# A change to a kernel

A Trainium2 kernel in raw Bass. Each change is traced through the code before it is run; then its result is given, and at the end why.

## The inputs

From the reference program:

~~~python
D_MODEL = 1024
BATCH = 1
SEQ = 512
DEPTH = 1
HG_HEADS = 4
HG_HEAD_K = 128
HG_HEAD_V = 128
HG_KEY = HG_HEADS * HG_HEAD_K
HG_VAL = HG_HEADS * HG_HEAD_V
GLA_HEADS = 4
GLA_HEAD_K = 64
GLA_HEAD_V = 128
GLA_KEY = GLA_HEADS * GLA_HEAD_K
GLA_VAL = GLA_HEADS * GLA_HEAD_V
GLA_GATE_RANK = 16
GLA_GATE_NORMALIZER = 16.0
MIX_WIDTH = HG_VAL + GLA_VAL
IN_SPLITS = (HG_KEY, HG_KEY, HG_VAL, HG_VAL, GLA_KEY, GLA_KEY, GLA_VAL, GLA_GATE_RANK, GLA_VAL)
IN_WIDTH = sum(IN_SPLITS)
CHUNK = 64
PEER_HEADS = 8
PEER_N_KEYS = 128
PEER_N_EXPERTS = PEER_N_KEYS * PEER_N_KEYS
PEER_QUERY_DIM = 256
PEER_HALF = PEER_QUERY_DIM // 2
PEER_TOPK = 16
PEER_BLOCK = 128
EPS = 1e-6
D_MIX = D_MODEL
HEAD_DIM = 64
RET_WIDTH = D_MIX // 2
SB_WIDTH = D_MIX - RET_WIDTH
N_RET_HEADS = RET_WIDTH // HEAD_DIM
N_SB_HEADS = SB_WIDTH // HEAD_DIM
RET_CHUNK = 128
SB_BLOCK = 128
ROPE_BASE = 10000.0
IN_COLS = 4 * RET_WIDTH + 3 * SB_WIDTH
N_KEYS = 128
N_EXPERTS = N_KEYS * N_KEYS
def setup_inputs(seed=0):
    out = dict(first_inputs(seed))
    for name, value in second_inputs(seed + 1).items():
        if name != "x":
            out[name + "_2"] = value
    return out
def setup_inputs(seed=0):
    import zlib
    import numpy as np
    out = dict(_drawn_inputs(seed))
    spreads = {}
    factors = {'hg_lower_logits': 3.486,
     'hg_norm_g': 2.736,
     'sb_q_gain_2': 2.977,
     'sb_k_gain_2': 3.081,
     'gla_norm_g': 3.164,
     'norm2_g': 2.691}
    for name, (base, spread) in spreads.items():
        noise = np.random.default_rng([zlib.crc32(name.encode()), seed]).standard_normal(out[name].shape)
        drawn = base * np.exp(spread * noise) if base else spread * noise
        out[name] = __import__('jax').numpy.asarray(drawn.astype(out[name].dtype))
    for name, factor in factors.items():
        out[name] = (out[name] * factor).astype(out[name].dtype)
    return out
~~~

## The kernel

This version passes the check below. Parts that the changes do not touch are left out, as marked.

~~~python
from contextlib import ExitStack
import numpy as np
import concourse.bass as bass
from concourse import mybir
F32 = mybir.dt.float32
BF16 = mybir.dt.bfloat16
U32 = mybir.dt.uint32
I32 = mybir.dt.int32
ALU = mybir.AluOpType
ACT = mybir.ActivationFunctionType
AX_X = mybir.AxisListType.X
P = 128
D = 1024
KC = D // P
SEQ = 512
NT = SEQ // P
SEC = 512
CHUNK = 64
EPS = 1e-6
NH, TOPK, NKEY = 8, 16, 128
SLOTS = NH * TOPK
GATHERED = (0, 1)
# ... lines 23 to 39 left out
EARLY_HEADS = 6
GROUPS = SLOTS // RING
IN_TILE = (64, 32, 16, 8, 4, 2, 1)
# ... lines 43 to 48 stand in the diff
def constants():
    j, i = np.meshgrid(np.arange(P), np.arange(P), indexing="ij")
    levels = [((j // s) % 2 == 0) & (i // s == j // s + 1) for s in IN_TILE] + [i == j]
    rel = np.arange(SEQ)[None, :] - np.arange(P)[:, None]
# ... lines 53 to 71 left out
    return sum(by_scalar(a, b) for a in range(QUARTERS) for b in range(BATCHES)) * layer \
# ... lines 73 to 96 left out
def unit_table():
    short = [FIRST_UNITS + (e + 1) * SHORT_UNITS // (EARLY - AHEAD) for e in range(EARLY - AHEAD)]
    done, table = 0.0, []
# ... lines 100 to 113 left out
CHUNKS = 7 * NT
# ... lines 115 to 122 left out
def bank_of(n):
    return 0 if ALONE <= n < CHUNKS else n % 2
def uses(b, n):
    return sum(bank_of(m) == b for m in range(n))
# ... lines 127 to 132 left out
        self.eng, self.sem, self.n = eng, sem, 0
# ... lines 134 to 141 left out
    def next(self, sem, by=1):
        self.n[sem.name] = self.n.get(sem.name, 0) + by
        self.eng.wait_ge(sem, self.n[sem.name])
def build(nc, a, out, mod_dram, x_dram, two_pi):
    with ExitStack() as ctx:
        def sb(name, cols, dt=F32):
            return ctx.enter_context(nc.sbuf_tensor(name, [P, cols], dt))[:, :]
        def sem(name):
            return ctx.enter_context(nc.semaphore(name))
        psum = ctx.enter_context(nc.psum_tensor("psum", [P, 8 * 512], F32))[:, :]
        ps = [psum[:, n * 512:(n + 1) * 512] for n in range(8)]
        x = sb("x", NT * D).rearrange("p (t d) -> p t d", t=NT)
        hn = sb("hn", NT * D).rearrange("p (t d) -> p t d", t=NT)
        hT_ = sb("hT", NT * D)
        hT = hT_.rearrange("p (k n) -> p k n", k=KC)
        w_ = sb("w", 2 * KC * SEC)
        wsec = [w_[:, s * KC * SEC:(s + 1) * KC * SEC].rearrange("p (k n) -> p k n", k=KC) for s in range(2)]
        big = sb("big", 64 * 256)
        wsec.append(big[:, 48 * 256:64 * 256].rearrange("p (k n) -> p k n", k=KC))
        modm = sb("mod", 6 * D)
        mod = modm.rearrange("p (r d) -> p r d", r=6)
        rows = sb("rows", 3 * D).rearrange("p (r d) -> p r d", r=3)
        tmp = sb("tmp", 12 * 256 + 128)
        srow = sb("srow", 1024)
# ... lines 166 to 171 stand in the diff
        qT = part(big, 0, 12).rearrange("p (g n) -> p g n", g=6)
        kT = part(big, 12, 12).rearrange("p (g n) -> p g n", g=6)
        cum = part(big, 24, 12).rearrange("p (g n) -> p g n", g=6)
        v1 = part(big, 36, 16).rearrange("p (m t n) -> p m t n", m=2, t=NT)
# ... lines 176 to 182 stand in the diff
        w_low = rows[:, 2, 0:KC * 16].rearrange("p (k n) -> p k n", k=KC)
        w_up = rows[0:16, 2, 256:512]
        tot = part(small, 0, 0.1875)
        offs = part(rows[:, 2, :], 2, 0.5625).rearrange("p (l g c) -> p l g c", l=3, g=6)
        among, causal = lev_[:, 0:7 * P].bitcast(I32), lev_[:, 7 * P:8 * P]
        keysT = part(big, 32, 8).rearrange("p (m n) -> p m n", m=16)
        qst = [part(big, 40 + 2 * b, 2) for b in range(2)]
        hn_, x_ = [v.rearrange("p t d -> p (t d)") for v in (hn, x)]
# ... lines 191 to 235 left out
        g_part_ = part(tmp, 5, 1.5, BF16)
        g_part = g_part_.rearrange("p (r t) -> p r t", r=3)
        gate = part(tmp, 6.5, 2)
# ... lines 239 to 244 stand in the diff
        dec = [part(big, 56 + 2 * b, 2) for b in range(2)]
        sin = part(big, 60, 0.5).rearrange("p (t n) -> p t n", t=NT)
        nsin = part(big, 60.5, 0.5).rearrange("p (t n) -> p t n", t=NT)
        cos = part(big, 61, 0.5).rearrange("p (t n) -> p t n", t=NT)
        ang = part(big, 61.5, 0.5).rearrange("p (t n) -> p t n", t=NT)
        turn = part(big, 62, 0.5).rearrange("p (t n) -> p t n", t=NT)
        rt = [part(tmp, 2 * n, 2) for n in range(2)]
        sq = part(tmp, 4, 2)
# ... lines 253 to 259 stand in the diff
        stick_sq = [part(tmp, 8 + b, 1) for b in range(2)]
        ss_sticks = small[:, 160:192]
        pos = small[:, 200:204].bitcast(I32)
# ... lines 263 to 265 left out
        ss = small[:, 0:32]
# ... lines 267 to 269 left out
        nt_ = small[:, 128:160]
        a8, g8, c8 = [[small[:, n + RING * b:n + RING * (b + 1)] for b in range(2)] for n in (160, 168, 176)]
        ccol = sb("ccol", 64)
        lb = sb("lb", 64)
        lb3 = lb[:, 0:24].rearrange("p (r h) -> p r h", r=6)
# ... lines 275 to 281 stand in the diff
        bp = [part(big, 9.5, 0.5, U32)] + [part(top_, 2 + 0.5 * (b % 2), 0.5, U32) for b in (0, 1, 0)]
        gT = part(top_, 3, 1)
# ... lines 284 to 290 stand in the diff
        def ada_bank(n):
            return ps[1] if n == ADA_LAST else ps[7]
        ones = sb("ones", P)
# ... lines 294 to 302 left out
        row_in = sem("rows_landed")
        w_landed = [sem(f"w_landed{s}") for s in range(3)]
        dec_in = [sem(f"decay_landed{s}") for s in range(2)]
# ... lines 306 to 309 left out
        pj_free = [sem(f"projection_read{b}") for b in range(2)]
        tr_done = sem("transposed")
        tr_free = [sem(f"transposed_read{b}") for b in range(2)]
        src_ready = sem("to_transpose")
        ss_done = sem("squares_ready")
        heads_summed = sem("squares_of_head_summed")
# ... lines 316 to 318 left out
        dve_to_act = sem("dve_to_act")
# ... lines 320 to 327 left out
        pv_done = sem("values_summed")
        pv_used = sem("values_read")
# ... lines 330 to 336 left out
        u_free, v_free = sem("u_slots_free"), sem("v_slots_free")
# ... lines 338 to 342 left out
        mod_in, gate_in = sem("modulation_landed"), sem("last_gate_landed")
        z_done = sem("sticks_scored")
# ... lines 345 to 347 left out
        ar_done = sem("stick_logs_summed")
        w_exp = sem("weights_raised")
        w_added = sem("own_logs_added")
# ... lines 351 to 356 stand in the diff
        picks_copied = sem("dense_picks_copied")
        x_stored, x_back, gathered_x_back = sem("x_stored"), sem("x_back"), sem("gathered_x_back")
        ub_in = [sem(f"u_block_landed{b}") for b in range(UV)]
# ... lines 360 to 375 left out
        for first in (9, 26):
            slot_of[first:first + 8] = [(2, 1 - slot_of[first - 1], slot_of[first - 1])[n % 3] for n in range(8)]
        def tr_bank(n):
            return ps[(6 if 24 <= n < 28 else 2) + n % 2]
# ... lines 380 to 389 left out
        def _(sp):
# ... lines 391 to 407 left out
            def set_x_aside(layer):
                sp.wait_ge(src_ready, 12 if layer == 0 else 40)
                for t in range(NT):
                    sp.dma_start(x_dram[t * P:(t + 1) * P, :], x[:, t, :]).then_inc(x_stored, 16)
            def expert_blocks(layer):
                for e in range(UV, EARLY + UV):
                    first_block(layer, e)
                for e in range(NKEY):
# ... lines 416 to 428 left out
                    if layer == 0 and e in MOD_BACK:
                        r = MOD_BACK[e]
                        sp.wait_ge(blk_done, NKEY)
                        sp.wait_ge(top_ready, len(GATHERED))
                        row = a["norm1_gain_2"] if r == 5 else mod_dram[0, r * D:(r + 1) * D]
                        sp.dma_start(mod[:, r, :], row.partition_broadcast(P)).then_inc(first_in, 16)
            for t in range(NT):
                sp.dma_start(x[:, t, :], a["x"][t * P:(t + 1) * P, :]).then_inc(x_in, 16)
            sp.dma_start(rows[:, 0, :], a["norm1_g"].partition_broadcast(P)).then_inc(gain_in, 16)
# ... lines 438 to 453 left out
            sp.dma_start(srow[:, 0:128], a["hg_norm_g"].partition_broadcast(P)).then_inc(cst_in, 16)
            sp.dma_start(srow[:, 128:256], a["gla_norm_g"].partition_broadcast(P)).then_inc(cst_in, 16)
# ... lines 456 to 466 left out
            sp.wait_ge(src_ready, NT)
# ... lines 468 to 476 left out
            sp.dma_start(rows[:, 1, :], a["norm2_g"].partition_broadcast(P)).then_inc(row_in, 16)
            for n in range(5, 8):
                load_section(n)
            sp.wait_ge(pv_done, 7)
            for t in range(2):
                sp.dma_start(x[:, t, :], a["x"][t * P:(t + 1) * P, :]).then_inc(x_again[0], 16)
            sp.wait_ge(pv_done, 8)
# ... lines 484 to 486 left out
            sp.wait_ge(pv_used, 8)
# ... lines 488 to 490 left out
            sp.dma_start(rows[:, 2, :], a["norm_f_g"].partition_broadcast(P)).then_inc(keys_in, 16)
# ... lines 492 to 500 left out
            sp.wait_ge(u_free, len(GATHERED) * SLOTS)
            load_section(17)
            sp.wait_ge(v_free, len(GATHERED) * SLOTS)
            load_section(18)
            sp.wait_ge(blk_summed, NKEY)
            sp.dma_start(rows[:, 1, :], a["norm2_gain_2"].partition_broadcast(P)).then_inc(row_in, 16)
            sp.dma_start(srow[:, 0:512], a["ret_norm_gain_2"].partition_broadcast(P)).then_inc(row_in, 16)
            sp.dma_start(srow[:, 512:576], a["sb_q_gain_2"].partition_broadcast(P)).then_inc(row_in, 16)
            sp.dma_start(srow[:, 576:640], a["sb_k_gain_2"].partition_broadcast(P)).then_inc(row_in, 16)
            sp.dma_start(srow[:, 640:704], a["sb_out_gain_2"].partition_broadcast(P)).then_inc(row_in, 16)
            sp.dma_start(lev_[:, 0:3 * P], a["c_sticks"]).then_inc(row_in, 16)
            sp.wait_ge(src_ready, 16)
            sp.dma_start(rows[:, 2, :], mod_dram[0, 5 * D:].partition_broadcast(P)).then_inc(gate_in, 16)
            for n in range(19, 24):
                load_section(n)
            for h in range(8):
                if h >= 2:
                    sp.wait_ge(wt_ready, NT * (h - 1))
                else:
                    sp.wait_ge(blk_ready, NKEY)
                sp.dma_start(dec[h % 2], a["c_decay"][h]).then_inc(dec_in[h % 2], 16)
                if h == 1:
# ... lines 523 to 530 stand in the diff
            load_section(28)
            set_x_aside(1)
            for e in range(UV):
# ... lines 534 to 541 left out
            for n, t in enumerate(DENSE):
                for c in range(2):
                    cs = slice(c * SEC, (c + 1) * SEC)
                    sp.wait_ge(out_ready, len(GATHERED) + 2 * n + c + 1)
                    sp.dma_start(out[t * P:(t + 1) * P, cs], x[:, t, cs]).then_inc(out_done, 16)
            sp.wait_ge(out_done, 16 * (len(GATHERED) + 2 * len(DENSE)))
        @block.tensor
        def _(pe):
            seen = Seen(pe)
            n_out, n_tr, n_sec = [0], [0], [0]
            def next_bank():
# ... lines 553 to 555 left out
                if uses(b, n):
                    pe.wait_ge(pj_free[b], uses(b, n))
# ... lines 558 to 570 left out
            def transpose4(blocks):
                n = n_tr[0]
                n_tr[0] += 1
                if n >= 2:
                    pe.wait_ge(tr_free[n % 2], n // 2)
                for b, s in enumerate(blocks):
                    last = nc.tensor.transpose(tr_bank(n)[:, b * P:(b + 1) * P], s, ident)
                last.then_inc(tr_done, 1)
            def transposes_read():
                for b in range(2):
                    pe.wait_ge(tr_free[b], (n_tr[0] + 1 - b) // 2)
# ... lines 582 to 589 left out
            def mixed_to_queries():
                base = n_tr[0] // 2
# ... lines 592 to 602 left out
                def turned_so_far(tiles):
                    for b in range(2):
                        pe.wait_ge(tr_free[b], base + tiles)
# ... lines 606 to 786 left out
            def values(h, st, v_of, width, first=False, bank=ps[0]):
                if not first:
                    seen.next(pv_used)
                for t in range(NT):
                    for j in range(t + 1):
                        last = nc.tensor.matmul(bank[:, t * width:(t + 1) * width], st[:, j, t * P:(t + 1) * P], v_of(j),
                                                start=j == 0, stop=j == t)
                last.then_inc(pv_done, 1)
# ... lines 795 to 801 left out
            full, heads = slice(0, P), [slice(0, 64), slice(64, P)]
            of_group = [(g, full) for g in range(4)] + [(4 + n // 2, heads[n % 2]) for n in range(4)]
            pe.wait_ge(pj_free[1], uses(1, ALONE))
# ... lines 805 to 872 left out
            project_and_turn(behind_first=turn_one)
            project_and_turn(behind_first=turn_one)
            project_tokens(behind_first=turn_one)
# ... lines 876 to 909 stand in the diff
                    if m >= 2:
# ... lines 911 to 920 stand in the diff
                        sums = key_sums[h % 2][:, 0, :] if j == 1 else key_sums[h % 2][:, 1:3, :]
                        last = nc.tensor.matmul(bank[:, 2 * P:SEQ - j * P], sticks[:, 1, :], sums, start=False, stop=True)
# ... lines 923 to 928 stand in the diff
            queries(1)
            first_experts(1)
            dense_experts(1)
        @block.scalar
        def _(act):
            seen, step, steps, root_step = Seen(act), Chain(act, c_act), Chain(act, c_spread), Chain(act, c_root)
            n_out, n_tr = [0], [0]
# ... lines 936 to 942 left out
            def turned(dst):
                n = n_tr[0]
                n_tr[0] += 1
                act.wait_ge(tr_done, n + 1)
                nc.scalar.activation(dst, tr_bank(n).rearrange("p (c n) -> p c n", c=4), ACT.Copy).then_inc(tr_free[n % 2], 1)
            def turned_keys(t):
                n = n_tr[0]
                n_tr[0] += 1
                act.wait_ge(tr_done, n + 1)
                bank = tr_bank(n).rearrange("p (c n) -> p c n", c=4)
                nc.scalar.activation(skT[0:64, :, t * P:(t + 1) * P], bank[0:64], ACT.Copy)
                nc.scalar.activation(sk_odd[64:P, :, t * P:(t + 1) * P], bank[64:P], ACT.Copy).then_inc(tr_free[n % 2], 1)
# ... lines 955 to 964 left out
            def squares(t):
                nc.scalar.activation(hn[:, t, :], x[:, t, :], ACT.Square, accum_out=ss[:, t:t + 1]).then_inc(ss_done, 1)
            def head_out(h, width, at, done, square=None, summed=0, of=ps[0]):
                act.wait_ge(pv_done, done)
                bank = of[:, 0:NT * width].rearrange("p (t n) -> p t n", t=NT)
                last = nc.scalar.activation(hn[:, :, at + h * width:at + (h + 1) * width], bank, ACT.Copy)
                if square is not None:
                    if summed:
                        act.wait_ge(heads_summed, summed)
                    last = nc.scalar.activation(square.rearrange("p (t n) -> p t n", t=NT), bank, ACT.Square)
                last.then_inc(pv_used, 1)
# ... lines 976 to 986 left out
            def take(i):
# ... lines 988 to 995 left out
                elif s == 3:
                    dst = qT[:, 4 + c, :] if c < 2 else kT[:, 2 + c, :]
# ... lines 998 to 1005 left out
            def modulation(n):
# ... lines 1007 to 1011 left out
                nc.scalar.activation(mod_row, ada_bank(n)[0:1, :], ACT.Copy).then_inc(ada_copied, 1)
# ... lines 1013 to 1028 left out
            for i in range(ALONE + 2):
                take(i)
                if i == 1:
                    seen.next(low_done)
                    nc.scalar.activation(glow, ps[4][0:16, :], ACT.Copy).then_inc(low_copied, 1)
# ... lines 1034 to 1048 left out
            for h in range(8):
                act.wait_ge(far_done, h + 1)
                if h >= 2:
                    act.wait_ge(pv_done, h - 1)
                st = near[h % 2]
                nc.scalar.activation(st[:, 0:2, 256:512], ps[2].rearrange("p (j n) -> p j n", j=2), ACT.Copy)
                nc.scalar.activation(st[:, 0, P:2 * P], ps[3][:, 0:P], ACT.Copy)
                nc.scalar.activation(st[:, 2, 3 * P:4 * P], ps[3][:, P:2 * P], ACT.Copy).then_inc(far_copied, 1)
                if h == 0:
                    modulation(ADA_LAST)
                g = {0: 1, 1: 2, 2: 3, 3: 4, 5: 5}.get(h, 0)
                if h == 6:
# ... lines 1061 to 1066 stand in the diff
                    take(i)
                if g:
                    exponentials(g, 2)
                if h >= 1:
                    head_out(h - 1, P, 0, h, wide_sq, h - 1, ps[1])
# ... lines 1072 to 1076 left out
            def mixed_to_queries(layer):
                def tile_squares(t, outputs=2):
                    skip(outputs)
                    for b in range(2):
                        act.wait_ge(pj_free[b], uses(b, n_out[0]))
# ... lines 1082 to 1098 left out
            act.wait_ge(pv_used, 8)
            mixed_to_queries(0)
            def queries(layer):
                for m in range(33):
                    if m < 32:
# ... lines 1104 to 1106 left out
                        nc.scalar.activation(qst[m % 2][:, 0:2 * P], bank[:, 0:2 * P], ACT.Copy).then_inc(free, 1)
# ... lines 1108 to 1123 left out
            def copy_picks(layer, n):
# ... lines 1125 to 1128 left out
                nc.scalar.activation(gT[:, cols], ps[6 + n][:, 2 * P:3 * P], ACT.Copy).then_inc(picks_copied, 1)
            def block_gelu(layer, e):
# ... lines 1131 to 1134 left out
                nc.scalar.activation(zg(e), ps[4 + e % 2][:, 0:ND], ACT.Gelu).then_inc(blk_gelu, 1)
# ... lines 1136 to 1146 left out
            def copy_gates(layer, q, m):
# ... lines 1148 to 1150 left out
                nc.scalar.activation(gates[q % 2][:, :, 2 * m:2 * m + 2, :],
                                     ps[6 + m % 2].rearrange("p (j i a) -> p a j i", a=QA, i=8), ACT.Copy).then_inc(ga_copied, 1)
# ... lines 1153 to 1217 left out
            def tile_out(dst, t):
                bank, free = projected()
                nc.scalar.activation(dst[:, t, :], bank, ACT.Copy).then_inc(free, 1)
# ... lines 1221 to 1250 left out
            def turned_queries(t):
                turned(sqT[:, :, t * P:(t + 1) * P])
            for turned_heads in (turned_queries, turned_keys):
                for t in range(NT):
                    bank, free = projected()
                    nc.scalar.activation(sq, bank, ACT.Square).then_inc(ss_done, 1)
                    root(8)
# ... lines 1258 to 1299 stand in the diff
            dense_acts(1)
        @block.vector
        def _(dve):
            seen, step, chosen = Seen(dve), Chain(dve, c_dve), Chain(dve, c_top)
            picks, spreads = Chain(dve, c_picks), Chain(dve, c_first)
            n_out = [0]
            tt, ts, stt = nc.vector.tensor_tensor, nc.vector.tensor_scalar, nc.vector.scalar_tensor_tensor
            def spread(v, shape):
                while len(v.shape) < len(shape):
                    v = v.unsqueeze(len(v.shape))
                return v.to_broadcast(shape)
# ... lines 1311 to 1318 left out
            def rstd(n, count, at=0, sums=ss):
                c = slice(at, at + n)
                ts(var[:, c], sums[:, c], 1.0 / count, EPS, ALU.mult, ALU.add).then_inc(var_ready, 1)
# ... lines 1322 to 1327 left out
            def normed_tile(t, gain, shift=None):
# ... lines 1329 to 1332 left out
                last.then_inc(src_ready, 1)
# ... lines 1334 to 1338 left out
            nc.vector.memset(ones, 1.0).then_inc(dve_to_act, 1)
            for t in (2, 3):
                dve.wait_ge(x_in, 16 * NT)
                nc.vector.tensor_tensor_reduce(out=hn[:, t, :], in0=x[:, t, :], in1=x[:, t, :], scale=1.0, scalar=0.0,
                                               op0=ALU.mult, op1=ALU.add, accum_out=ss[:, t:t + 1]).then_inc(ss_done, 1)
# ... lines 1344 to 1350 left out
            tt(lb3[:, 1, :], lb3[:, 1, :], lb3[:, 2, :], ALU.subtract).then_inc(dve_to_act, 1)
# ... lines 1352 to 1373 left out
            def forget(c):
                n = NT + c
                dve.wait_ge(pj_free[n % 2], uses(n % 2, n + 1))
                step(ts(cum[:, c, :], kT[:, c, :], lb3[:, 5, c:c + 1], lb3[:, 4, c:c + 1], ALU.mult, ALU.add))
                ts(kT[:, c, :], cum[:, c, :], -1.0, 1.0, ALU.mult, ALU.add).then_inc(dve_to_act, 1)
# ... lines 1379 to 1484 left out
            def by_head(v, n, width):
                return v.rearrange("p (h n) -> p h n", n=width), [P, n, width]
# ... lines 1487 to 1786 left out
            def add_rows(layer, g):
# ... lines 1788 to 1794 left out
                for b in range(RING):
# ... lines 1796 to 1802 left out
                    last.then_inc(v_free, 1)
                    dve.wait_ge(v_free, n + 1)
# ... lines 1805 to 1826 left out
            def rotated(t):
                nonlocal n_rt
                bank, free, count = projected()
                if n_rt >= 2:
                    dve.wait_ge(tr_done, 32 + n_rt - 1)
                if n_rt:
                    dve.wait_ge(src_ready, 4 * NT + n_rt)
# ... lines 1834 to 1841 left out
                tt(r, r, t3, ALU.add).then_inc(src_ready, 1)
            skip(2 * NT)
            dve.wait_ge(row_in, 16 * 7)
            step(ts(srow[:, 512:576], srow[:, 512:576], 64 ** -0.5, None, ALU.mult))
            step(nc.vector.tensor_copy(ident16, ident))
            ts(later_keys, sticks[:, 2, :], 2.0 ** 100, -2.0 ** 100, ALU.mult, ALU.add).then_inc(later_ready, 1)
            for m in range(2):
                for t in range(NT):
# ... lines 1850 to 1853 left out
                    if n_rt >= 2:
                        dve.wait_ge(tr_done, 32 + n_rt - 1)
                    dve.wait_ge(src_ready, 4 * NT + n_rt)
                    r = rt[n_rt % 2]
                    n_rt += 1
                    r3, shape = by_head(r, 8, 64)
                    tt(r3, by_head(bank, 8, 64)[0], spread(rs[:, 0:8], shape), ALU.mult).then_inc(free, 1)
                    dve.wait_ge(free, count)
                    g = srow[:, 512 + 64 * m:576 + 64 * m].unsqueeze(1).to_broadcast(shape)
                    tt(r3, r3, g, ALU.mult).then_inc(src_ready, 1)
            for m in range(2):
# ... lines 1865 to 1910 stand in the diff
                    wd = SEQ - j * P
# ... lines 1912 to 1919 stand in the diff
                        stick_squares(m // NT - 2)
                if n < STICKS:
                    h, j = n // NT, NT - 1 - n % NT
                    wd = SEQ - j * P
                    dve.wait_ge(ln_ready, n + 1)
                    if j == NT - 1:
# ... lines 1926 to 1939 stand in the diff
                step(tt(sh, sh, spread(rs[:, 8 * t:8 * t + 8], sshape), ALU.mult))
                tt(sh, sh, srow[:, 640:704].unsqueeze(1).to_broadcast(sshape), ALU.mult).then_inc(src_ready, 1)
            for t, s in OUT_ORDER:
                bank, free, count = projected()
                cs = slice(s * SEC, (s + 1) * SEC)
                step(tt(t3, bank, mod[:, 2, cs], ALU.mult))
# ... lines 1946 to 1953 left out
        def _(pool):
# ... lines 1955 to 1965 left out
            for layer in range(2):
                for n in range(4 * GROUPS):
                    kind, g = unit(n)
                    t, at = g // GROUPS, layer * 2 * GROUPS + g
                    if kind == "u":
                        pool.wait_ge(top_ready, layer * len(GATHERED) + t + 1)
                        fetch(layer_u[layer], ur, u_in, u_free, at, t, g % GROUPS)
# ... lines 1973 to 1993 stand in the diff
           "w_out_2", "peer_w_query_2", "peer_down_2", "peer_up_2"]
def kernel(**inputs):
# ... lines 1996 to 2017 left out
~~~

## The check

Each version is built for the chip and then run in the instruction-level simulator with its race detector on. The run must end, and the outputs must be finite and agree with the reference within bounds. A version can fail by a data race, a semaphore race, a deadlock, NaN or inf, wrong values, a read of memory that it has not written, or a refusal by the build. The simulator fills memory that was never written with NaN and refuses most reads of bytes that still belong to an earlier tile.

## Change 1, to the kernel above

~~~diff
--- before.py
+++ after.py
@@ -43,6 +43,7 @@
 NLEV = len(IN_TILE) + 1
 LOOK = 2
 STICKS = 8 * NT
+AHEAD_HEADS = 3
 NEG = -3.0e38
 TWO_PI = 6.283185307179586
 ROUND = 12582912.0
@@ -166,6 +167,7 @@
         lev_ = sb("levels", NLEV * P)
         ident = sb("ident", P)
         small = sb("small", 256)
+        top_ = sb("chosen", 1024)
         def part(base, at_kib, kib, dt=F32):
             v = base[:, int(at_kib * 256):int((at_kib + kib) * 256)]
             return v if dt == F32 else v.bitcast(dt)
@@ -176,7 +178,6 @@
         sg1 = modm[:, 0:4096].rearrange("p (m t n) -> p m t n", m=2, t=NT)
         NQK = len(IN_TILE) + 2
         qk = [part(big, 52 + 2 * n, 2) for n in range(6)] + [modm[:, 4096 + 512 * n:4608 + 512 * n] for n in range(3)]
-        st1 = [hT_[:, b * 2048:(b + 1) * 2048].rearrange("p (j n) -> p j n", j=NT) for b in range(2)]
         ex = [part(tmp, 2 * n, 2) for n in range(3)]
         reset = part(tmp, 10, 2)
         glow = srow[0:16, 512:1024]
@@ -239,6 +240,7 @@
         y = ysum = part(tmp, 8.5, 4)
         rqT, rkT, sqT, skT = [part(big, 8 * n, 8).rearrange("p (g n) -> p g n", g=4) for n in range(4)]
         sk_odd = part(modm, 0, 8).rearrange("p (g n) -> p g n", g=4)
+        rk_odd = [v.rearrange("p (g n) -> p g n", g=2) for v in (rows[:, 0, :], part(modm, 20, 4))]
         rv = part(big, 32, 8).rearrange("p (t n) -> p t n", t=NT)
         sv = part(big, 40, 8).rearrange("p (t n) -> p t n", t=NT)
         rg = part(big, 48, 8).rearrange("p (t n) -> p t n", t=NT)
@@ -253,7 +255,12 @@
         t3 = part(tmp, 6, 2)
         ab = [part(tmp, 2 * n, 2) for n in range(LOOK + 2)]
         z_bank = [ps[1], ps[4], ps[5]]
-        stay = [part(big, 8 * n, 8).rearrange("p (j n) -> p j n", j=NT) for n in range(2)]
+        def triangle(base, at):
+            widths = [SEQ - j * P for j in range(NT)]
+            return [base[:, at + sum(widths[:j]):at + sum(widths[:j + 1])] for j in range(NT)]
+        stay = [triangle(w_, 1280 * n) for n in range(2)]
+        weights = [triangle(hT_, 1280 * n) for n in range(2)]
+        ret = [triangle(hT_, 2560), [top_[:, 0:512], top_[:, 512:896], w_[:, 3328:3584], w_[:, 3584:3712]]]
         wide_sq = part(tmp, 10, 2)
         near = [x_[:, b * 2048:(b + 1) * 2048].rearrange("p (j n) -> p j n", j=NT) for b in range(2)]
         ada_w = [v.rearrange("p (k n) -> p k n", k=2) for v in (x[:, 0, :], x[:, 1, :], x[:, 2, :], rows[:, 0, :], rows[:, 1, :])]
@@ -275,7 +282,6 @@
         bg = lb[:, 32:34]
         keyno = sb("key_numbers", P)
         keyno16 = sb("key_numbers_16", P // 2).bitcast(BF16)
-        top_ = sb("chosen", 1024)
         ia = [part(top_, 0, 0.5), part(big, 46, 0.5)]
         ib = [part(top_, 0.5, 0.5), part(big, 46.5, 0.5)]
         bv = [part(big, 9, 0.5)] + [part(top_, 1 + 0.5 * (b % 2), 0.5) for b in (0, 1, 0)]
@@ -284,7 +290,7 @@
         y_dense = [psum[:, n * D:(n + 1) * D] for n in range(len(DENSE))]
         sticks = lev_[:, 0:3 * P].rearrange("p (m n) -> p m n", m=3)
         later_keys, ident16 = [lev_[:, 3 * P + n * P // 2:3 * P + (n + 1) * P // 2].bitcast(BF16) for n in range(2)]
-        key_sums = [part(rows[:, 0, :], 2 * n, 1.5).rearrange("p (m n) -> p m n", m=3) for n in range(2)]
+        key_sums = [part(w_, 10 + 1.5 * n, 1.5).rearrange("p (m n) -> p m n", m=3) for n in range(2)]
         ada_b = [part(tmp, 6 + 2 * b, 2) for b in range(2)]
         ada_sum = [part(top_, 2 * b, 2) for b in range(2)] + [x[:, 3, b * SEC:(b + 1) * SEC] for b in range(2)]
         mod_row = srow[0:1, 512:1024]
@@ -351,6 +357,8 @@
         wt_ready = sem("weights_ready")
         later_ready = sem("later_keys_ready")
         others_zeroed = sem("rows_of_other_head_zeroed")
+        ret_scored, ret_done, ret_used = sem("retention_scored"), sem("retention_values_summed"), sem("retention_values_read")
+        ret_summed, rg_ready = sem("squares_of_retention_summed"), sem("gate_times_gain_ready")
         keys_added = sem("stays_of_later_tiles_added")
         picks_ready = sem("dense_picks_ready")
         picks_turned = sem("dense_picks_turned")
@@ -523,8 +531,9 @@
                     sp.wait_ge(pj_done, outputs_through(22) + 1)
                     sp.dma_start(modm[:, 2 * D:5 * D], mod_dram[0, 2 * D:5 * D].partition_broadcast(P)).then_inc(mod_in, 16)
             load_section(24)
+            sp.wait_ge(ar_done, STICKS)
             load_section(25)
-            sp.wait_ge(pv_used, 8 + 16)
+            sp.wait_ge(pv_used, 8 + 8)
             load_section(26)
             sp.dma_start(keysT, layer_keys[1].rearrange("d (m n) -> d m n", m=16)).then_inc(keys_in, 16)
             load_section(27)
@@ -876,34 +885,52 @@
             transposes_read()
             for b in range(2):
                 pe.wait_ge(pj_free[b], uses(b, n_out[0]))
-            for h in range(8):
-                prt = heads[h % 2]
+            def head_values(bank, st, v_of, done):
+                for t in range(NT):
+                    for j in range(t + 1):
+                        last = nc.tensor.matmul(bank[:, t * 64:(t + 1) * 64], st[j][:, (t - j) * P:(t - j + 1) * P], v_of(j),
+                                                start=j == 0, stop=j == t)
+                last.then_inc(done, 1)
+            def ret_score(h, j):
+                n = h * NT + j
+                if n >= 2:
+                    pe.wait_ge(wt_ready, n - 1)
+                keys = rk_odd[h // 4][:, h // 2 % 2, :] if h % 2 else rkT[:, h // 2, :]
+                nc.tensor.matmul(ps[2 + n % 2][:, 0:SEQ - j * P], keys[:, j * P:(j + 1) * P], rqT[:, h // 2, j * P:SEQ],
+                                 start=True, stop=True).then_inc(ret_scored, 1)
+            def ret_values(h):
+                pe.wait_ge(wt_ready, (h + 1) * NT)
+                if h:
+                    pe.wait_ge(ret_used, h)
+                if h > AHEAD_HEADS:
+                    pe.wait_ge(pv_used, 8 + h - AHEAD_HEADS)
+                head_values(ps[0][:, 256:512], ret[h % 2], lambda j: rv[:, j, h * 64:(h + 1) * 64], ret_done)
+            pe.wait_ge(others_zeroed, 3)
+            for h in range(AHEAD_HEADS):
                 for j in range(NT):
-                    n = h * NT + j
-                    if n >= 4:
-                        pe.wait_ge(wt_ready, n - 3)
-                    nc.tensor.matmul(ps[4 + n % 4][:, 0:SEQ - j * P], rkT[prt, h // 2, j * P:(j + 1) * P],
-                                     rqT[prt, h // 2, j * P:SEQ], start=True, stop=True).then_inc(z_done, 1)
-                if h >= 1:
-                    pe.wait_ge(wt_ready, h * NT)
-                    values(h - 1, st1[(h - 1) % 2], lambda j: rv[:, j, (h - 1) * 64:h * 64], 64, first=h == 1)
-            pe.wait_ge(wt_ready, 8 * NT)
-            values(7, st1[1], lambda j: rv[:, j, 448:512], 64)
+                    ret_score(h, j)
+                if h:
+                    ret_values(h - 1)
             pe.wait_ge(later_ready, 1)
-            pe.wait_ge(others_zeroed, 2)
+            pe.wait_ge(others_zeroed, 5)
             def score(h, j, bank):
                 nc.tensor.matmul(bank[:, 0:SEQ - j * P], (skT, sk_odd)[h % 2][:, h // 2, j * P:(j + 1) * P],
                                  sqT[:, h // 2, j * P:SEQ], start=True, stop=False)
                 return nc.tensor.matmul(bank[:, 0:P], ident16, later_keys, start=False, stop=True)
             def stick_values(h):
                 pe.wait_ge(w_exp, NT * (h + 1))
-                values(8 + h, st1[h % 2], lambda i: sv[:, i, h * 64:(h + 1) * 64], 64, False)
+                if h:
+                    seen.next(pv_used)
+                pe.wait_ge(ret_used, min(8, AHEAD_HEADS + h + 1))
+                head_values(ps[0][:, 0:256], weights[h % 2], lambda i: sv[:, i, h * 64:(h + 1) * 64], pv_done)
             for n in range(STICKS + LOOK):
                 if n < STICKS:
                     h, j = n // NT, NT - 1 - n % NT
                     if n > LOOK:
                         pe.wait_ge(z_used, n - LOOK)
                     score(h, j, z_bank[n % (LOOK + 1)]).then_inc(z_done, 1)
+                if AHEAD_HEADS * NT + n < 8 * NT:
+                    ret_score(AHEAD_HEADS + n // NT, n % NT)
                 m = n - LOOK
                 if m >= 0:
                     h, j = m // NT, NT - 1 - m % NT
@@ -911,10 +938,9 @@
                         pe.wait_ge(w_added, m - 1)
                     bank = ps[6 + m % 2]
                     pe.wait_ge(sp_ready, m + 1)
-                    last = nc.tensor.matmul(bank[:, 0:SEQ - j * P], sticks[:, 0, :], stay[h % 2][:, j, j * P:SEQ],
-                                            start=True, stop=j == NT - 1)
+                    last = nc.tensor.matmul(bank[:, 0:SEQ - j * P], sticks[:, 0, :], stay[h % 2][j], start=True, stop=j == NT - 1)
                     if j < NT - 1:
-                        last = nc.tensor.matmul(bank[:, P:2 * P], sticks[:, 1, :], stay[h % 2][:, j + 1, (j + 1) * P:(j + 2) * P],
+                        last = nc.tensor.matmul(bank[:, P:2 * P], sticks[:, 1, :], stay[h % 2][j + 1][:, 0:P],
                                                 start=False, stop=j == NT - 2)
                     if j < NT - 2:
                         pe.wait_ge(keys_added, 2 * h + NT - 2 - j)
@@ -923,6 +949,8 @@
                     last.then_inc(ar_done, 1)
                     if h and j == NT - 2:
                         stick_values(h - 1)
+                if n % NT == 1 and AHEAD_HEADS - 1 + n // NT < 8:
+                    ret_values(AHEAD_HEADS - 1 + n // NT)
             stick_values(7)
             seen.next(pv_used)
             mixed_to_queries()
@@ -1061,6 +1089,7 @@
                     act.wait_ge(pj_free[0], uses(0, 6 * NT))
                     for c in range(NT):
                         nc.scalar.activation(sg1[:, 0, c, :], sg1[:, 0, c, :], ACT.Silu)
+                    nc.scalar.preload_act_table_set("natural_log_exp_and_others")
                 if g:
                     exponentials(g, 5)
                 for i in chunks_of_head(h)[:1]:
@@ -1258,42 +1287,58 @@
                     if t:
                         turned_heads(t - 1)
                 turned_heads(3)
-            for dst in (rqT, rkT):
-                for t in range(NT):
-                    turned(dst[:, :, t * P:(t + 1) * P])
+            for t in range(NT):
+                turned(rqT[:, :, t * P:(t + 1) * P])
+            for t in range(NT):
+                n = n_tr[0]
+                n_tr[0] += 1
+                act.wait_ge(tr_done, n + 1)
+                bank = tr_bank(n).rearrange("p (c n) -> p c n", c=4)
+                nc.scalar.activation(rkT[0:64, :, t * P:(t + 1) * P], bank[0:64], ACT.Copy)
+                nc.scalar.activation(rk_odd[0][64:P, :, t * P:(t + 1) * P], bank[64:P, 0:2], ACT.Copy)
+                nc.scalar.activation(rk_odd[1][64:P, :, t * P:(t + 1) * P], bank[64:P, 2:4], ACT.Copy).then_inc(tr_free[n % 2], 1)
             skip(2 * NT)
             for t in range(NT):
                 bank, free = projected()
                 nc.scalar.activation(rg[:, t, :], bank, ACT.Silu).then_inc(free, 1)
-            for h in range(8):
-                head_out(h, 64, 0, 8 + h + 1)
             nc.scalar.preload_act_table_set("natural_log_exp_and_others")
+            def ret_out(h):
+                act.wait_ge(ret_done, h + 1)
+                nc.scalar.activation(hn[:, :, h * 64:(h + 1) * 64], ps[0][:, 256:512].rearrange("p (t n) -> p t n", t=NT), ACT.Copy)\
+                    .then_inc(ret_used, 1)
+            for h in range(AHEAD_HEADS - 1):
+                ret_out(h)
             for n in range(STICKS + LOOK):
                 if n < STICKS:
                     wd = SEQ - (NT - 1 - n % NT) * P
                     z, l = z_bank[n % (LOOK + 1)][:, 0:wd], ab[n % (LOOK + 2)][:, 0:wd]
-                    act.wait_ge(z_done, STICKS + n + 1)
+                    act.wait_ge(z_done, n + 1)
                     if n >= LOOK + 2:
                         act.wait_ge(w_added, n - LOOK - 1)
                     step(nc.scalar.activation(l, z, ACT.Abs))
                     step(nc.scalar.activation(l, l, ACT.Exp, scale=-1.0))
                     nc.scalar.activation(l, l, ACT.Ln, bias=1.0).then_inc(ln_ready, 1)
-                if n in (2, 5, 8, 11):
+                if n in (1, 8, 16, 24):
+                    p = n // 8
                     seen.next(dve_to_act)
-                    act.wait_ge(heads_summed, 8 + n // 3)
-                    nc.scalar.activation(wide_sq, hn[:, n // 3, 0:512], ACT.Square).then_inc(ss_done, 1)
-                if n == 14:
+                    if p:
+                        act.wait_ge(ret_summed, p)
+                    nc.scalar.activation(wide_sq.rearrange("p (t n) -> p t n", t=NT), hn[:, :, p * P:(p + 1) * P], ACT.Square)\
+                        .then_inc(ss_done, 1)
+                if n == 26:
                     root(8 * NT)
                 m = n - LOOK
                 if m >= 0:
                     h, j = m // NT, NT - 1 - m % NT
                     act.wait_ge(w_added, m + 1)
-                    w = st1[h % 2][:, j, j * P:SEQ]
+                    w = weights[h % 2][j]
                     nc.scalar.activation(w, w, ACT.Exp).then_inc(w_exp, 1)
-                    if j == 0 and h >= 1:
-                        head_out(h - 1, 64, 512, 8 + 8 + h, stick_sq[(h - 1) % 2], 8 + 4 + h - 2 if h >= 3 else 0)
-            head_out(7, 64, 512, 8 + 8 + 8, stick_sq[1], 8 + 4 + 6)
-            act.wait_ge(pv_used, 8 + 16)
+                    if j == 1 and h >= 1:
+                        head_out(h - 1, 64, 512, 8 + h, stick_sq[(h - 1) % 2], 8 + h - 2 if h >= 3 else 0)
+                if n % NT == 2 and AHEAD_HEADS - 1 + n // NT < 8:
+                    ret_out(AHEAD_HEADS - 1 + n // NT)
+            head_out(7, 64, 512, 8 + 8, stick_sq[1], 8 + 6)
+            act.wait_ge(pv_used, 8 + 8)
             mixed_to_queries(1)
             queries(1)
             first_acts(1)
@@ -1865,46 +1910,50 @@
                 for t in range(NT):
                     rotated(t)
             skip(NT)
-            for h in range(8):
-                if h == 3:
-                    dve.wait_ge(mod_in, 16)
-                    step(stt(rows[:, 1, :], mod[:, 4, :], 1.0, rows[:, 1, :], ALU.add, ALU.mult))
-                dve.wait_ge(dec_in[h % 2], 16 * (h // 2 + 1))
-                if h >= 2:
-                    dve.wait_ge(pv_done, 8 + h - 1)
+            def ret_weights(h, j):
+                n = h * NT + j
+                if j == 0:
+                    dve.wait_ge(dec_in[h % 2], 16 * (h // 2 + 1))
+                    if h >= 2:
+                        dve.wait_ge(ret_done, h - 1)
+                dve.wait_ge(ret_scored, n + 1)
+                wd = SEQ - j * P
+                tt(ret[h % 2][j], ps[2 + n % 2][:, 0:wd], dec[h % 2][:, 0:wd], ALU.mult).then_inc(wt_ready, 1)
+            for h in range(AHEAD_HEADS):
                 for j in range(NT):
-                    n = h * NT + j
-                    dve.wait_ge(z_done, n + 1)
-                    wd = SEQ - j * P
-                    tt(st1[h % 2][:, j, j * P:SEQ], ps[4 + n % 4][:, 0:wd], dec[h % 2][:, 0:wd], ALU.mult).then_inc(wt_ready, 1)
-            def centred(t):
-                rv_, rshape = by_head(hn[:, t, 0:512], 8, 64)
-                mean = nt_[:, 0:8]
-                step(nc.vector.tensor_reduce(mean, rv_, AX_X, ALU.add))
-                step(ts(mean, mean, 1.0 / 64, None, ALU.mult))
-                tt(rv_, rv_, spread(mean, rshape), ALU.subtract).then_inc(dve_to_act, 1)
-                step(tt(rg[:, t, :], rg[:, t, :], srow[:, 0:512], ALU.mult))
+                    ret_weights(h, j)
+            def centred(p):
+                pair = hn[:, :, p * P:(p + 1) * P].rearrange("p t (h n) -> p t h n", n=64)
+                mean = nt_[:, 0:8].rearrange("p (t h) -> p t h", h=2)
+                dve.wait_ge(ret_used, 2 * p + 2)
+                step(nc.vector.tensor_reduce(mean, pair, AX_X, ALU.add))
+                step(ts(nt_[:, 0:8], nt_[:, 0:8], 1.0 / 64, None, ALU.mult))
+                tt(pair, pair, mean.unsqueeze(3).to_broadcast([P, NT, 2, 64]), ALU.subtract).then_inc(dve_to_act, 1)
             def gated(t):
                 rv_, rshape = by_head(hn[:, t, 0:512], 8, 64)
                 step(tt(rv_, rv_, spread(rs[:, 8 * t:8 * t + 8], rshape), ALU.mult))
+                dve.wait_ge(rg_ready, t + 1)
                 step(tt(hn[:, t, 0:512], hn[:, t, 0:512], rg[:, t, :], ALU.mult))
             def stick_squares(h):
-                dve.wait_ge(pv_used, 8 + 8 + h + 1)
+                dve.wait_ge(pv_used, 8 + h + 1)
                 nc.vector.tensor_reduce(ss_sticks.rearrange("p (t h) -> p t h", t=NT)[:, :, h],
                                         stick_sq[h % 2].rearrange("p (t n) -> p t n", t=NT), AX_X, ALU.add).then_inc(heads_summed, 1)
             for n in range(STICKS + LOOK + 1):
-                if n in (1, 4, 7, 10):
-                    dve.wait_ge(pv_used, 8 + 8)
-                    centred(n // 3)
-                if n in (3, 6, 9, 12):
+                if n in (1, 7, 15, 23):
+                    centred((n + 1) // 8)
+                if n in (2, 9, 17, 25):
+                    p = n // 8
                     seen.next(ss_done)
-                    t = n // 3 - 1
-                    nc.vector.tensor_reduce(ss[:, 8 * t:8 * t + 8], by_head(wide_sq, 8, 64)[0], AX_X, ALU.add).then_inc(heads_summed, 1)
-                if n == 15:
-                    dve.wait_ge(heads_summed, 8 + NT)
+                    nc.vector.tensor_reduce(ss.rearrange("p (t h) -> p t h", t=NT)[:, :, 2 * p:2 * p + 2],
+                                            wide_sq.rearrange("p (t h n) -> p t h n", t=NT, n=64), AX_X, ALU.add).then_inc(ret_summed, 1)
+                if n == 13:
+                    dve.wait_ge(mod_in, 16)
+                    step(stt(rows[:, 1, :], mod[:, 4, :], 1.0, rows[:, 1, :], ALU.add, ALU.mult))
+                if n == 27:
+                    dve.wait_ge(ret_summed, 4)
                     rstd(8 * NT, 64)
-                if n in (16, 18, 20, 22):
-                    gated(n // 2 - 8)
+                if n in (28, 29, 30, 31):
+                    gated(n - 28)
                 m = n - LOOK
                 if 0 <= m < STICKS:
                     h, j = m // NT, NT - 1 - m % NT
@@ -1912,8 +1961,8 @@
                     dve.wait_ge(ar_done, m + 1)
                     dve.wait_ge(z_used, m + 1)
                     if j == NT - 1:
-                        dve.wait_ge(pv_done, 8 + 8 + h - 1)
-                    tt(st1[h % 2][:, j, j * P:SEQ], ps[6 + m % 2][:, 0:wd], ab[m % (LOOK + 2)][:, 0:wd], ALU.add).then_inc(w_added, 1)
+                        dve.wait_ge(pv_done, 8 + h - 1)
+                    tt(weights[h % 2][j], ps[6 + m % 2][:, 0:wd], ab[m % (LOOK + 2)][:, 0:wd], ALU.add).then_inc(w_added, 1)
                 m = n - LOOK - 1
                 if m >= 0:
                     if m % NT == 1 and m // NT >= 2:
@@ -1926,14 +1975,16 @@
                         if h >= 2:
                             dve.wait_ge(ar_done, NT * (h - 1))
                         else:
-                            dve.wait_ge(z_done, STICKS + 1)
-                    sv_ = stay[h % 2][:, j, j * P:SEQ]
+                            dve.wait_ge(z_done, 1)
+                    sv_ = stay[h % 2][j]
                     z, l = z_bank[n % (LOOK + 1)][:, 0:wd], ab[n % (LOOK + 2)][:, 0:wd]
                     stt(sv_, z, 0.0, l, ALU.max, ALU.add).then_inc(sp_ready, 1)
                     stt(l, z, 0.0, l, ALU.min, ALU.subtract).then_inc(z_used, 1)
+                if AHEAD_HEADS * NT + n < 8 * NT:
+                    ret_weights(AHEAD_HEADS + n // NT, n % NT)
             stick_squares(6)
             stick_squares(7)
-            dve.wait_ge(heads_summed, 8 + NT + 8)
+            dve.wait_ge(heads_summed, 8 + 8)
             rstd(8 * NT, 64, 0, ss_sticks)
             for t in TURNS:
                 sh, sshape = by_head(hn[:, t, 512:1024], 8, 64)
@@ -1973,21 +2024,31 @@
                     else:
                         fetch(layer_v[layer], vr, v_in, v_free, at, t, g % GROUPS)
                 if layer == 0:
+                    pool.wait_ge(v_free, len(GATHERED) * SLOTS)
+                    nc.gpsimd.memset(rkT[64:P], 0.0).then_inc(others_zeroed, 1)
                     pool.wait_ge(blk_summed, NKEY)
+                    nc.gpsimd.memset(rk_odd[0][0:64], 0.0).then_inc(others_zeroed, 1)
+                    pool.wait_ge(src_ready, 16)
+                    nc.gpsimd.memset(rk_odd[1][0:64], 0.0).then_inc(others_zeroed, 1)
                     nc.gpsimd.memset(skT[64:P], 0.0).then_inc(others_zeroed, 1)
-                    pool.wait_ge(src_ready, 16)
                     nc.gpsimd.memset(sk_odd[0:64], 0.0).then_inc(others_zeroed, 1)
                     add = nc.gpsimd.tensor_tensor
+                    pool.wait_ge(others_zeroed, 5)
+                    pool.wait_ge(row_in, 16 * 7)
+                    for t in range(NT):
+                        n = CHUNKS + 8 + 32 + 6 * NT + t
+                        pool.wait_ge(pj_free[bank_of(n)], uses(bank_of(n), n + 1))
+                        add(rg[:, t, :], rg[:, t, :], srow[:, 0:512], ALU.mult).then_inc(rg_ready, 1)
                     for h in range(8):
                         s, k = stay[h % 2], key_sums[h % 2]
                         if h >= 2:
                             pool.wait_ge(ar_done, NT * (h - 1))
                         pool.wait_ge(sp_ready, NT * h + 2)
-                        add(k[:, 0, :], s[:, 3, 3 * P:SEQ], s[:, 2, 3 * P:SEQ], ALU.add).then_inc(keys_added, 1)
+                        add(k[:, 0, :], s[3], s[2][:, P:2 * P], ALU.add).then_inc(keys_added, 1)
                         pool.wait_ge(keys_added, 2 * h + 1)
                         pool.wait_ge(sp_ready, NT * h + 3)
-                        add(k[:, 1, :], s[:, 2, 2 * P:3 * P], s[:, 1, 2 * P:3 * P], ALU.add)
-                        add(k[:, 2, :], k[:, 0, :], s[:, 1, 3 * P:SEQ], ALU.add).then_inc(keys_added, 1)
+                        add(k[:, 1, :], s[2][:, 0:P], s[1][:, P:2 * P], ALU.add)
+                        add(k[:, 2, :], k[:, 0, :], s[1][:, 2 * P:3 * P], ALU.add).then_inc(keys_added, 1)
 _INPUTS = ["x", "norm1_g", "w_in", "hg_lower_logits", "hg_norm_g", "gla_w_gate_up", "gla_b_gate", "gla_norm_g", "w_out",
            "norm2_g", "peer_w_q", "peer_u", "peer_v", "norm_f_g", "c_2", "positions_2", "ada_w_2", "ada_b_2",
            "norm1_gain_2", "norm2_gain_2", "w_in_2", "ret_norm_gain_2", "sb_q_gain_2", "sb_k_gain_2", "sb_out_gain_2",
~~~

### Trace

1. Hunks in order.
- `AHEAD_HEADS = 3`; `top_` allocated earlier, same size; `st1` removed.
- `rk_odd`: `rows[:, 0, :]` and `modm` columns 5120:6144 (`mod[:, 5, :]`).
- `stay` moves to `w_` 0:2560; `weights` in `hT_` 0:2560; `ret` in `hT_` 2560:3840, `top_` 0:896, `w_` 3328:3712; `key_sums` in `w_` 2560:3328.
- Five new semaphores; SP gains an `ar_done` wait; `pv_used` counts drop by 8.
- PE: retention scores in `ps[2]`/`ps[3]`, retention values in `ps[0][:, 256:512]`, interleaved with the stick loop.
- ACT: a table preload, split key copies, `ret_out`, moved squares, `root` and `head_out`.
- DVE: `ret_weights`, `centred` by pair, shifted trips.
- Pool: three more memsets, the `rg` multiply, new slices.

2. Layout. A triangle is 512+384+256+128 = 1280 columns. `w_` 0:3712 lies inside `wsec[0]` (0:4096) with no overlap among the parts. `hT_` ends at 3840 of 4096. Slices `s[2][:, P:2*P]` and `s[1][:, 2*P:3*P]` are query tile 3, matching the old indices. The new `load_section(25)` waits `ar_done >= STICKS`; Pool's last adds precede `keys_added` 16, which PE waits before `ar_done` 32. The slot of section 24, which loads with no new wait, is decided in lines left out.

3. Zeroed halves. `others_zeroed` is raised five times; PE waits 3 (`rkT`, both `rk_odd`), then 5. ACT writes the complementary partitions. `rk_odd[1]` is cleared after `src_ready >= 16`, when the layer-2 norm has used `mod[:, 5, :]`. Even head: `rkT[:, h//2]` with rows 64:128 zero. Odd head 5: `rk_odd[1][:, 0]`, copied from group 2, which is 5//2. The product selects the right head.

4. Score banks. `ret_score` n waits `wt_ready >= n-1`, the DVE read of score n-2 in the same bank. `ret_weights` waits `ret_done >= h-1` before reusing `ret[h % 2]`. In the prologue, DVE's h=2 needs `ret_values(0)`, issued after the h=1 scores; PE's score n=10 needs `wt_ready` 9, supplied after that. In the loop, head 3+q begins at trip 4q and needs `ret_done >= 2+q`, i.e. `ret_values(1+q)` from trip 4q-3 or the prologue. No cycle here.

5. Does bank `ps[0]`, now holding two regions on all 128 partitions, see two engines at once? The Trainium skill, page "PSUM — Partial Sum Buffer", states that two engines on one bank and quadrant collide even on disjoint columns. Accessors: PE `ret_values`, PE `stick_values`, ACT `ret_out`, ACT `head_out`.
- PE order: RV(2) trip 1, RV(3) trip 5, SV(0) trip 7 (m=5, h=1, j=2), RV(4) trip 9, SV(1) trip 11, RV(5) 13, SV(2) 15, RV(6) 17, SV(3) 19, RV(7) 21, SV(4) 23.
- ACT order: `ret_out(2)` trip 2, `ret_out(3)` trip 6, `head_out(0)` trip 8 (m=6, j=1), `ret_out(4)` trip 10, `head_out(1)` trip 12.
- RV(h) waits `ret_used >= h` and, for h>3, `pv_used >= 8+h-3`: RV(4) waits 9, which is `head_out(0)` finished. RV(7) waits 12, `head_out(3)`.
- SV(h) waits `ret_used >= min(8, h+4)`: SV(0) waits `ret_out(3)`; SV(4) waits all 8.
- Each ACT read waits the done semaphore on its group's last matmul, and the next PE group waits that read.

6. The `seen.next(pv_used)` count. Previously `values(0, first=True)` skipped a wait, seven retention and eight stick calls waited, and the final `seen.next` made 16 waits for 16 increments ending at 8+16, so the base is 8. Now SV(1..7) wait 9..15 and the final wait is 16, the eighth `head_out`. SV(1) waits 9 = `head_out(0)`. In `head_out` with a square, the increment rides on the Square, the later read of the bank; that page states ScalarE's queue is strict FIFO. Accumulation groups in the bank never interleave on PE, so `start` clears only finished groups' bits. Bank 0 alternates strictly.

7. Cross-engine cycles in the loop. PE trip 9: RV(4) needs `wt_ready >= 20` (DVE trip 7), `ret_used` 4 (ACT trip 6), `pv_used` 9 (ACT trip 8). ACT trip 8 needs `z_done` 9, `w_added` 7 (DVE trip 8, after `ar_done` 7 from PE trip 8) and `dve_to_act` from `centred(1)` at DVE trip 7, which needs `ret_used` 4. All arrive before PE trip 9 ends. SV(0) at PE trip 7 needs `w_exp` 4 (ACT trip 5) and `ret_out(3)` (ACT trip 6, after RV(3) at PE trip 5). `centred(3)` at DVE trip 23 needs `ret_out(7)`, ACT trip 22, which needs `w_added` 21 from DVE trip 22. ACT trip 1 needs `centred(0)` at DVE trip 1, needing only the prologue's `ret_out(0..1)`. DVE trip 2 needs that Square. Satisfied.

8. Does `root` at ACT trip 26 against `rstd` at DVE trip 27 block? `rstd` raises `var_ready`; `root` presumably consumes it, body left out. The passing code had `root` at 14 and `rstd` at 15, the same offset, but the counts still need running. ACT at trip 26 has issued `ln_ready` 27 and `w_exp` 24. DVE trip 26 needs `ln_ready` 27, `ar_done` 25 (PE trip 26), `pv_done >= 8+6-1 = 13` (SV(4), trip 23) and, at trip 24, `stick_squares(3)` needing `head_out(3)` at ACT trip 20. PE reaches trip 26 with only `pv_used` 12 and `w_exp` 20 from ACT. SV(5) comes at trip 27. DVE arrives at trip 27 unhindered.

9. `wide_sq` and sums. Square p waits `ret_summed >= p`; the first relies on layer 1's reads being long done. `ss[t, 2p:2p+2]` matches `gated`'s `rs[:, 8*t:8*t+8]`. `heads_summed` is now 8 plus stick sums: `head_out(h-1)` for h=3 waits 9, `stick_squares(0)`, the reader of `stick_sq[0]`; the final waits 14 and 16 agree. `weights` reuse: `pv_done >= 8+h-1` means SV(h-2) finished. `mean` rewritten at the next `centred` follows a subtract whose increment ACT awaited, and DVE then waited `ss_done`.

10. Pool's `rg` multiply. Index 28+8+32+24+t = 92+t depends on output counts in lines left out; 6·NT fits the six layer-2 sections preceding the gate (2+2+2) and the wait covers output n's Silu. `gated` waits `rg_ready`. Operands are SBUF only. `stay` writes begin after `z_done >= 1`, issued by PE after all projections read `wsec[0]`; `ret[1]` and `hT_` writes follow `ret_scored`, likewise later matmuls.

11. Weighing. No cycle and no unordered pair appears in the printed lines. The riskiest new access is the shared bank `ps[0]`, closed by `pe.wait_ge(pv_used, 8 + h - AHEAD_HEADS)` and `pe.wait_ge(ret_used, min(8, AHEAD_HEADS + h + 1))`. Residual risk sits in the unseen slot table for sections 24 and 25 and the Pool output index. The forecast is a pass.

Verdict before the run: it passes the check (chance of passing: 66 in 100).

### Result

The version passed the check.

## Why change 1 passed

A near version failed with a data race:

~~~text
PsumBankConflict: PSUM bank conflict (core 0): Activation READ(psum) and the earlier PE WRITE(psum) both use PSUM bank 0, partitions 0-31, and nothing orders them: the earlier instruction is PE instruction #6122 and engine Activation is only synchronized with PE instructions through #6111.
Prior Instruction I-8817 :  PE Matmult out=[dt.float32@psum_set+128:[[4096, 128], [1, 64]]] in=[dt.float32@big_set+11264:[[16384, 128], [1, 64]], dt.float32@hT_set+896:[[4096, 128], [1, 128]]] start_tensor_calc=False stop_tensor_calc=True tile_size=(128, 128) tile_position=(0, 0) 
[cut]
~~~

From that version to this one:

~~~diff
--- before.py
+++ after.py
@@ -903,4 +903,6 @@
                 if h:
                     pe.wait_ge(ret_used, h)
+                if h > AHEAD_HEADS:
+                    pe.wait_ge(pv_used, 8 + h - AHEAD_HEADS)
                 head_values(ps[0][:, 256:512], ret[h % 2], lambda j: rv[:, j, h * 64:(h + 1) * 64], ret_done)
             pe.wait_ge(others_zeroed, 3)
@@ -920,4 +922,5 @@
                 if h:
                     seen.next(pv_used)
+                pe.wait_ge(ret_used, min(8, AHEAD_HEADS + h + 1))
                 head_values(ps[0][:, 0:256], weights[h % 2], lambda i: sv[:, i, h * 64:(h + 1) * 64], pv_done)
             for n in range(STICKS + LOOK):
@@ -1331,5 +1334,5 @@
                     w = weights[h % 2][j]
                     nc.scalar.activation(w, w, ACT.Exp).then_inc(w_exp, 1)
-                    if j == 0 and h >= 1:
+                    if j == 1 and h >= 1:
                         head_out(h - 1, 64, 512, 8 + h, stick_sq[(h - 1) % 2], 8 + h - 2 if h >= 3 else 0)
                 if n % NT == 2 and AHEAD_HEADS - 1 + n // NT < 8:
~~~

The change puts two results into one bank: retention values in `ps[0][:, 256:512]` and stick values in `ps[0][:, 0:256]`. TensorE writes one half and ScalarE reads the other, so disjoint columns protect nothing. The Trainium skill, page "PSUM — Partial Sum Buffer", states that two engines on one bank and quadrant collide even at different addresses, and the message applies the same rule.

Two waits make the bank alternate. `pe.wait_ge(ret_used, min(8, AHEAD_HEADS + h + 1))` holds `stick_values(0)` at trip 7 until `ret_out(3)` is done. `pe.wait_ge(pv_used, 8 + h - AHEAD_HEADS)` holds `ret_values(4)` at trip 9 until `head_out(0)` is done, and `j == 1` places that read at trip 8.

The near version lacked both waits. Its prior instruction, I-8817, writes `psum_set+128`, which is tile t=2 of the stick half. Its operands `big_set+11264` (`sv`, j=2, h=0) and `hT_set+896` (`weights[0][2]`) mark it as `stick_values(0)`. The message is cut before it names the reader. The code fixes it: `ret_out(2)` comes before the `w_exp` count of 4 that `stick_values(0)` awaits, and `head_out(0)` and all later reads follow its `pv_done`. That leaves `ret_out(3)`, whose own wait is only `ret_done >= 4`, so the `ret_used` wait closes the reported pair.

Before the change, bank 0 held one result at a time, and `seen.next(pv_used)` with `pv_done` was enough. No version with only one of the two waits is shown.

On a chip. No chip run of this version is shown, and a pass in the simulator leaves that open.

The trace in hindsight. Step 5 decided it: it listed the four accessors of `ps[0]` by trip and found both cross waits, including SV(0) behind `ret_out(3)`, the pair of the near version's message. One clause of step 8 is false: TensorE does not reach trip 26 with only `pv_used` 12 and `w_exp` 20 from ScalarE, since `stick_values(4)` also waits `ret_used >= 8`. `ret_out(7)` raises that count at trip 22, so the step's conclusion holds.

Steps 2, 8 and 10 rested on left-out lines: the slots of sections 24 and 25, the body of `root`, and the output count behind index 92+t. Step 6 inferred the base 8 of `seen.next(pv_used)` from the passing code's constants. The pass settles these doubts for the simulator only.

To carry over. When two interleaved matmul streams write different columns of one PSUM bank, check that each stream's write waits for the evacuation of the other stream's result as well as its own, and run the trips to see that the awaited read is issued early enough.
